# A change to a kernel

A Trainium2 kernel in raw Bass. Each change is traced through the code before it is run; then its result is given, and at the end why.

## The inputs

From the reference program:

~~~python
D_MODEL = 1024
BATCH = 1
SEQ = 512
DEPTH = 1
DEC_BATCH = 8
DEC_SEQ = 4
PAST_LEN = 1024
PAGE_SIZE = 128
HEAD_DIM = 64
CONV_CH = D_MODEL // 4
WINDOWS = (128, 512, 2048)
DILATIONS = (1, 4, 16)
N_DIL_GROUPS = len(WINDOWS)
HEADS_PER_GROUP = (D_MODEL - CONV_CH) // (N_DIL_GROUPS * HEAD_DIM)
N_ATTN_HEADS = N_DIL_GROUPS * HEADS_PER_GROUP
ATTN_WIDTH = N_ATTN_HEADS * HEAD_DIM
N_STEPS = WINDOWS[0] // DILATIONS[0]
N_KEYS = N_STEPS + 1
BLK = 128
CONV_K = 3
N_BUCKETS = 32
MAX_DISTANCE = WINDOWS[-1]
N_EXPERTS = 64
TOP_K = 8
N_ROUTE_GROUPS = 8
TOPK_GROUPS = 4
D_EXPERT = D_MODEL // 4
ROUTED_SCALE = 2.5
MOE_CHUNK = 512
RMS_EPS = 1e-6
N_PROJ = 3 * ATTN_WIDTH + 3 * CONV_CH
kernel_name = 'hymba_dilated_swa_shortconv_moe_step'
~~~

The reference program's inputs, by name, type and shape:

~~~text
x_prompt: float32 [1, 512, 1024]
x_sample: float32 [8, 4, 1024]
c_prompt: float32 [1, 1024]
c_sample: float32 [8, 1024]
cache_k_w128: float32 [1, 8, 128, 4, 64]
cache_v_w128: float32 [1, 8, 128, 4, 64]
cache_k_w512: float32 [1, 8, 512, 4, 64]
cache_v_w512: float32 [1, 8, 512, 4, 64]
cache_k_w2048: float32 [1, 8, 1024, 4, 64]
cache_v_w2048: float32 [1, 8, 1024, 4, 64]
state_conv: float32 [1, 8, 2, 256]
rel_bias: float32 [32, 12]
norm1_g: float32 [1, 1024]
norm2_g: float32 [1, 1024]
w_ada: float32 [1, 1024, 6144]
b_ada: float32 [1, 6144]
w_in: float32 [1, 1024, 3072]
q_norm_g: float32 [1, 64]
k_norm_g: float32 [1, 64]
conv_w: float32 [1, 3, 256]
w_o: float32 [1, 1024, 1024]
w_router: float32 [1, 1024, 64]
b_router: float32 [1, 64]
w_gate_e: float32 [1, 64, 1024, 256]
w_up_e: float32 [1, 64, 1024, 256]
w_down_e: float32 [1, 64, 256, 1024]
w_gate_s: float32 [1, 1024, 256]
w_up_s: float32 [1, 1024, 256]
w_down_s: float32 [1, 256, 1024]
~~~

## The kernel

This version passes the check below. Parts that the changes do not touch are left out, as marked.

~~~python
from contextlib import ExitStack
import numpy as np
import concourse.bass as bass
from concourse import mybir
F32 = mybir.dt.float32
BF16 = mybir.dt.bfloat16
I32 = mybir.dt.int32
ALU = mybir.AluOpType
ACT = mybir.ActivationFunctionType
AX = mybir.AxisListType.X
P = 128
D = 1024
KD = D // P
# ... lines 14 to 16 left out
B = 8
T = 4
NS = B * T
NTOK = SEQ + NS
TILES = 5
SAMPLE = 4
ORDER = [4, 0, 1, 2, 3]
# ... lines 24 to 27 left out
AW = G * GW
CC = 256
NE = 64
# ... lines 31 to 38 left out
ADA_W = 2048
ADA_R = SEC // ADA_W
ADA_C = ADA_W // 512
PJ_W = 384
WO_W = (384, 384, 256)
# ... lines 44 to 49 left out
KEYS = (128, 128, 64)
SEG = tuple(k + NS for k in KEYS)
SOFF = (0, SEG[0], SEG[0] + SEG[1])
SW = sum(SEG)
HROW = D + NE
# ... lines 55 to 167 left out
WIDE = [(g, b) for g in (1, 2) for b in range(B)]
VUNITS = [WIDE[0]]
for _k in range(B):
    VUNITS += [WIDE[_k + 1], (0, _k)]
VUNITS += WIDE[B + 1:]
# ... lines 173 to 177 left out
COPY_UNITS = (2, 5)
COPY_STEPS = range(4, 18, 2)
# ... lines 180 to 187 stand in the diff
    slots = [7, 3, 4, 5, 6, 8, 2, 1]
    chunks = NPROJ // PJ_W
    items += [("proj", 0)]
    slots += [0]
    for c in range(chunks):
        items += [("ada", KD + 2 * c), ("ada", KD + 2 * c + 1)]
        slots += [2, 9]
        if c + 1 < chunks:
# ... lines 196 to 202 stand in the diff
    k_prompt, v_prompt, k_sample, v_sample = (kp0, kp1, kp2), (vp0, vp1, vp2), (ks0, ks1, ks2), (vs0, vs1, vs2)
    k_cache = (a["cache_k_w128"], a["cache_k_w512"], a["cache_k_w2048"])
    v_cache = (a["cache_v_w128"], a["cache_v_w512"], a["cache_v_w2048"])
    mods_d = nc.dram_tensor("mods_d", [1 + B, SEC], F32, kind="Internal").ap()
    new_d = nc.dram_tensor("new_d", [3, NS, AW], F32, kind="Internal").ap()
    bias_d = nc.dram_tensor("bias_d", [G * H, NVEC * VL], F32, kind="Internal").ap()
    h2_d = nc.dram_tensor("h2_d", [TR, HROW], F32, kind="Internal").ap()
    y_d = nc.dram_tensor("y_d", [TR, D], F32, kind="Internal").ap()
    z_d = nc.dram_tensor("z_d", [TR, D], F32, kind="Internal").ap()
# ... lines 212 to 219 left out
    with ExitStack() as ctx:
# ... lines 221 to 241 left out
        m_vr = take(TILES * AW)
        m_kn = take(5 * PJ_W)
        m_mod = take(4 * D)
        m_smp = take(7 * D)
        m_att = take(3072)
# ... lines 247 to 253 stand in the diff
        qT, kT = at(m_qk, 6, NTOK), at(m_qk + 6 * NTOK, 6, NTOK)
        h2T = at(m_qk, KD, NTOK)
        hs = at(m_qk + KD * NTOK, 2, NTOK)
        v_r = at(m_vr, TILES, AW)
        kn = [at(m_kn + PJ_W * i, PJ_W) for i in range(3)]
        sq = [at(m_kn + PJ_W * (3 + i), PJ_W) for i in range(2)]
        wt = [at(m_kn + PJ_W * i, PJ_W) for i in range(2)]
        tb = [at(m_mod + NVEC * P * i, NVEC, P) for i in range(2)]
        vm = at(m_mod + 2 * NVEC * P, GW + B * 2 * T)
        headmask, fold = vm[:, 0:GW], vm[:, GW:].rearrange("p (b s t) -> p b s t", b=B, s=2)
        vmul = [at(m_mod + 2 * NVEC * P + GW + B * 2 * T + GW * i, GW) for i in range(2)]
        part = at(m_mod + 3200, PJ_W, parts=NS)
# ... lines 266 to 272 left out
        m2 = [[at(m_smp + D * (3 * s + i), D) for i in range(3)] for s in range(2)]
# ... lines 274 to 315 left out
        h2_row = [at(m_att + D * i, D) for i in range(2)]
        sg = at(m_cv, 2, NTOK)
        y_row = [at(m_cv + 2 * NTOK + D * i, D) for i in range(2)]
        RW = TILES * NE
        r_sc, r_sel, r_ma, r_mr, r_m, r_g, r_pos, r_t8, r_gt, r_eq = (at(m_vr + RW * i, RW) for i in range(10))
        m_r = m_vr + 10 * RW
        r_gs, r_rank, r_gmb = (at(m_r + 40 * i, 40) for i in range(3))
        r_den = at(m_r + 120, TILES)
# ... lines 324 to 327 left out
        r_mb = r_m.bitcast(BF16)[:, 0:RW]
        e_cmp, e_ge, e_late = r_mr[0:NE, 0:NE], r_sel[0:NE, 0:NE], r_ma
        pos = at(m_vr + 6 * RW, TILES, ROLES * ITERS)
        rT = at(m_vr + 8 * RW, TILES * P, parts=NE)
# ... lines 332 to 354 left out
        pb = [ctx.enter_context(nc.psum_tensor(f"pb{i}", [P, 512], F32)) for i in range(8)]
# ... lines 356 to 362 left out
        s_m1, s_m2, s_wr = sem("s_m1"), sem("s_m2"), sem("s_wr")
# ... lines 364 to 378 left out
        s_S, s_add, s_mx, s_ex, s_P, s_Tp, s_T, s_O, s_Oe = (sem(n) for n in (
            "s_S", "s_add", "s_mx", "s_ex", "s_P", "s_Tp", "s_T", "s_O", "s_Oe"))
        s_wo, s_wg, s_x1 = sem("s_wo"), sem("s_wg"), sem("s_x1")
        s_caches, s_newrows = sem("s_caches"), sem("s_newrows")
        s_vm, s_mask, s_fold = sem("s_vm"), sem("s_mask"), sem("s_fold")
        s_ss2, s_var2, s_sd2, s_h2, s_h2p, s_h2T = (sem(n) for n in (
# ... lines 385 to 387 left out
        s_lg, s_rz, s_sc, s_su, s_sg, s_hs, s_sd_, s_ysh, s_M, s_G, s_gw, s_rT, s_meta = (
            sem(n) for n in ("s_lg", "s_rz", "s_sc", "s_su", "s_sg", "s_hs", "s_sd_", "s_ysh", "s_M", "s_G", "s_gw",
                             "s_rT", "s_meta"))
        s_route, s_pick = sem("s_route"), sem("s_pick")
# ... lines 392 to 400 left out
        items, slots_of = ring_items()
# ... lines 402 to 405 left out
        for n, (kind, i) in enumerate(items):
# ... lines 407 to 417 left out
        def ring_uses(kind, i):
            return items.index((kind, i))
        def ada_after(c):
            return (1, 3) if c < 6 else (0, 1)
        def tok(j):
            return slice(P * j, P * j + (NS if j == SAMPLE else P))
        def nt(j):
            return NS if j == SAMPLE else P
# ... lines 426 to 434 left out
        def _(eng):
# ... lines 436 to 440 left out
            eng.dma_start(b_rows[:], b_ada).then_inc(s_in, 16)
            eng.dma_start(cst[:], a["k_cst"]).then_inc(s_cst, 16)
# ... lines 443 to 449 stand in the diff
                        eng.wait_ge(s_ada, i0 + 1)
# ... lines 451 to 457 stand in the diff
                        eng.wait_ge(s_cT, 1)
                    dst, src = slot[:, 0:ADA_W], w_ada[:, i % KD, ADA_W * (i // KD):ADA_W * (i // KD + 1)]
                elif kind == "proj":
                    dst = slot.rearrange("p (k n) -> p k n", k=KD)
                    src = w_in[:, :, PJ_W * i:PJ_W * (i + 1)]
                elif kind == "wo":
                    dst = slot[:, 0:KD * WO_W[i]].rearrange("p (k n) -> p k n", k=KD)
                    src = w_o[:, :, sum(WO_W[:i]):sum(WO_W[:i + 1])]
                elif kind == "sdown":
                    dst = slot[:, 0:2 * D].rearrange("p (k n) -> p k n", k=2)
                    src = a["w_down_s"].rearrange("z (k p) n -> p (z k) n", p=P)
                else:
# ... lines 470 to 476 stand in the diff
            for tt in range(TILES):
                eng.dma_start(h2_d[tok(tt), D:HROW], r_g[0:nt(tt), NE * tt:NE * (tt + 1)]).then_inc(s_gw, 16)
# ... lines 479 to 491 left out
            load_gu(1, first[1])
            load_dn(0, first[0])
# ... lines 494 to 501 stand in the diff
            eng.wait_ge(s_sd_, 2 * TILES)
            load_gu(3, first[3])
# ... lines 504 to 520 left out
            for tt in ORDER:
                eng.dma_start(yf[tt][0:nt(tt), :], y_d[tok(tt), :]).then_inc(s_yf[tt], 16)
                eng.dma_start(zf[tt][0:nt(tt), :], z_d[tok(tt), :]).then_inc(s_yf[tt], 16)
            for j, tt in enumerate(ORDER):
                eng.wait_ge(s_fin, j + 1)
                eng.dma_start(ys if tt == SAMPLE else yp[tt], yf[tt][0:nt(tt), :]).then_inc(s_yout, 16)
# ... lines 527 to 530 left out
        def _(eng):
# ... lines 532 to 537 left out
            eng.dma_start(gq[:], a["q_norm_g"].to_broadcast([P, DH])).then_inc(s_tables, 16)
            eng.dma_start(gk[:], a["k_norm_g"].to_broadcast([P, DH])).then_inc(s_tables, 16)
            eng.dma_start(br[:], a["b_router"].to_broadcast([P, NE])).then_inc(s_tables, 16)
            eng.wait_ge(s_bev, 5)
            eng.dma_start(bias_d, bv[:]).then_inc(s_bvw, 16)
            def mods_out(r):
                for c in range(ADA_C):
                    c0 = ADA_W * r + 512 * c
                    eng.dma_start(mods_d[:, c0:c0 + 512], msb[32 * c:32 * c + 1 + B, :]).then_inc(s_modw, 16)
# ... lines 547 to 594 left out
            eng.wait_ge(s_add, H)
# ... lines 596 to 598 left out
            eng.wait_ge(s_add, 2 * H)
# ... lines 600 to 691 left out
        def _(eng):
# ... lines 693 to 700 left out
            for q in range(9):
                c0 = 32 * (q % 4)
# ... lines 703 to 750 left out
            for c in range(8):
                for j, tt in enumerate(ORDER if c < 6 else range(3)):
                    n = nt(tt)
                    z = 5 * c + j if c < 6 else 30 + 3 * (c - 6) + j
                    whole = pb[z % 2][0:n, 0:PJ_W]
                    if z < 30 and tt == SAMPLE:
                        eng.wait_ge(s_part, c + 1)
                        whole = part
                    if z == 20:
                        eng.wait_ge(s_ada, 2 * KD)
                        eng.activation(msb[:], pb[5][:, :], ACT.Copy).then_inc(s_msb, 1)
                    if z < 20:
# ... lines 763 to 765 left out
                        eng.activation(sq[z % 2][0:n, :], whole, ACT.Square).then_inc(s_sq, 1)
                        eng.wait_ge(s_var, z + 1)
                        eng.activation(ssq[z % 2][0:n, :], ssq[z % 2][0:n, :], ACT.Sqrt).then_inc(s_sd, 1)
                    elif z < 30:
                        eng.wait_ge(s_pj, pj_done(z))
                        eng.activation(v_r[0:n, tt, PJ_W * (c - 4):PJ_W * (c - 3)], whole,
                                       ACT.Copy).then_inc(s_pjv, 1)
                    elif z < 34:
# ... lines 774 to 776 left out
                        eng.activation(dst[:, SEQ:NTOK], pb[2 + z % 2][:, 0:NS], ACT.Copy).then_inc(s_pjv, 1)
# ... lines 778 to 781 left out
                    if z in COPY_UNITS:
                        eng.dma_start(*copies[FIRST_COPIES + COPY_UNITS.index(z)]).then_inc(s_caches, 16)
# ... lines 784 to 789 left out
            eng.dma_start(new_d[2], v_r[0:NS, SAMPLE, :]).then_inc(s_vout, 16)
            copied = FIRST_COPIES + len(COPY_UNITS)
            eng.wait_ge(s_snew, 1)
            for o in range(2):
                eng.activation(stn[:].rearrange("p g (e o n) -> p o g e n", e=2, o=2)[:, o],
                               pb[6 + o][0:NS, 0:2 * NS * G].rearrange("p (g e n) -> p g e n", g=G, e=2),
                               ACT.Copy).then_inc(s_snT, 1)
            eng.wait_ge(s_snew, 2)
            eng.activation(cso[:], pb[5][0:18, 0:CC], ACT.Copy).then_inc(s_snT, 1)
# ... lines 799 to 803 left out
            for u in range(18):
                if u in COPY_STEPS:
                    eng.dma_start(*copies[copied + COPY_STEPS.index(u)]).then_inc(s_caches, 16)
# ... lines 807 to 811 left out
                if u >= 2:
# ... lines 813 to 815 left out
                    eng.activation(catT[hb:hb + DH, 0:6, P * r:P * (r + 1)].rearrange("p (g e) n -> p e g n", e=2)[:, h // 2],
                                   pb[6][hb:hb + DH, 0:G * P].rearrange("p (g n) -> p g n", g=G),
                                   ACT.Copy).then_inc(s_Oe, 1)
                if u == 1:
                    eng.wait_ge(s_sPTp, 1)
                    eng.activation(spT[:, 0:2, :], pb[7][:, 0:256].rearrange("p (a b) -> p a b", a=2), ACT.Copy)
                    eng.activation(spT[0:64, 2, :], pb[7][0:64, 256:384], ACT.Copy).then_inc(s_sPT, 1)
                if u == 2:
                    eng.wait_ge(s_sPTp, 2)
                    eng.activation(spT[0:NS, 3:6, :], pb[7][0:NS, 0:384].rearrange("p (a b) -> p a b", a=3),
                                   ACT.Copy).then_inc(s_sPT, 1)
                if 1 <= u <= 16:
# ... lines 828 to 833 left out
                    eng.activation(pT_t[i][:, 0:512], pb[4][:, :], ACT.Copy).then_inc(s_T, 1)
                    eng.wait_ge(s_Tp, 2 * u)
                    eng.activation(pT_t[i][:, 512:768], pb[5][:, 0:256], ACT.Copy).then_inc(s_T, 1)
            eng.wait_ge(s_fold, len(WIDE))
            for hh in range(2):
                o = pb[7][DH * hh:DH * (hh + 1), 0:384].rearrange("p (q s n) -> p s q n", q=6, s=2)[:, hh]
                eng.activation(catT[DH * hh:DH * (hh + 1), 0:6, SEQ:NTOK], o, ACT.Copy).then_inc(s_sO, 1)
# ... lines 841 to 843 left out
            for kv, dsts in ((1, k_sample), (2, v_sample)):
                for g in range(G):
                    eng.dma_start(dsts[g][0, :, WB[g] - T:, :, :].rearrange("b t h d -> b t (h d)"),
                                  new_d[kv].rearrange("(b t) n -> b t n", t=T)[:, :, GW * g:GW * (g + 1)]
# ... lines 848 to 885 stand in the diff
                for half in range(2):
                    u = 2 * j + half
                    eng.wait_ge(s_sd_, u + 1)
                    eng.activation(y_row[j % 2][0:nt(tt), 512 * half:512 * half + 512], pb[YB[u % 4]][0:nt(tt), :],
                                   ACT.Copy).then_inc(s_ysh, 1)
                eng.wait_ge(s_ysh, 2 * j + 2)
                eng.dma_start(y_d[tok(tt), :], y_row[j % 2][0:nt(tt), :]).then_inc(s_yw[j % 2], 16)
            def x_evac(t, i):
                eng.wait_ge(s_tp, 6 * i + 2 * t + 1)
                eng.activation(xT[t][:, 0:4, :], pb[4][:, :].rearrange("p (k n) -> p k n", k=4), ACT.Copy
# ... lines 896 to 903 left out
            with eng.Fori(0, groups) as i:
# ... lines 905 to 911 left out
                def y_evac(t):
                    eng.wait_ge(s_dn, 6 * i + 2 * t + 1)
                    eng.activation(yo[t][:, 0:512], pb[2][:, :], ACT.Copy).then_inc(s_ya, 1)
# ... lines 915 to 928 left out
        def _(eng):
            ident, flip = const("ident"), const("flip")
            def turn(dst, src, parts):
                return eng.transpose(dst, src, ident[0:parts, 0:parts])
# ... lines 933 to 936 left out
            for k in range(KD):
                last = turn(pb[6][:, 9 * k:9 * k + 9], csig[:, P * k:P * (k + 1)], 9)
            last.then_inc(s_cT, 1)
            turn(pb[6][:, 192:211], rows19[:, 0:P], 19)
            turn(pb[6][:, 211:230], rows19[:, P:CC], 19)
            turn(pb[6][:, 230:230 + KD], rows8[:, :], KD).then_inc(s_cT, 1)
# ... lines 943 to 957 left out
            for q in range(9):
                if q >= 4:
                    eng.wait_ge(s_bev, q - 3)
                c0 = 32 * (q % 4)
# ... lines 962 to 972 left out
            for g in range(G):
                for t in range(T):
                    c0 = SW * t + SOFF[g]
# ... lines 976 to 996 left out
            def quarters(bank, width, xT, w, done):
                for k in range(KD):
                    c0 = NS * (k % 4)
                    mm = eng.matmul(bank[c0:c0 + NS, 0:width], lhsT=xT[:, k, tok(SAMPLE)], rhs=w[:, k, :],
                                    start=(k < 4), stop=(k >= KD - 4))
                    if k >= KD - 4:
                        mm.then_inc(done, 1)
            def qk_turn(z):
# ... lines 1005 to 1009 left out
                for m in range(3):
                    to, rows = pb[2 + z % 2][:, n * m:n * (m + 1)], kn[z % 3][0:n, P * m:P * (m + 1)]
                    if z < 10 and tt != SAMPLE:
                        last = eng.matmul(to, lhsT=rows, rhs=flip, start=True, stop=True)
                    else:
                        last = turn(to, rows, n)
# ... lines 1016 to 1049 left out
            for h in (0, 2, 1, 3):
                for g in range(G):
                    hb, q = DH * (h % 2), 2 * g + h // 2
                    c0 = 2 * NS * g + NS * (h // 2)
# ... lines 1054 to 1062 left out
            for g in range(G):
                turn(pb[7][:, SOFF[g]:SOFF[g] + KEYS[g]], st[0:KEYS[g], g, :], KEYS[g])
                last = turn(pb[7][:, SOFF[g] + KEYS[g]:SOFF[g] + SEG[g]], stn[:, g, :], NS)
            last.then_inc(s_snew, 1)
# ... lines 1067 to 1079 left out
            def fold_values(m):
# ... lines 1081 to 1087 left out
                mm.then_inc(s_fold, 1)
            for u in range(18):
                if u >= 2:
                    eng.wait_ge(s_add, u - 1)
# ... lines 1092 to 1118 left out
                if u == 1:
                    eng.wait_ge(s_smx, 2)
                    for g in range(G):
                        last = turn(pb[7][0:KEYS[g], P * g:P * (g + 1)], sp[:, SOFF[g]:SOFF[g] + KEYS[g]], P)
                    last.then_inc(s_sPTp, 1)
                if u == 2:
                    eng.wait_ge(s_sPT, 1)
                    for g in range(G):
                        last = turn(pb[7][0:NS, P * g:P * (g + 1)], sp[:, SOFF[g] + KEYS[g]:SOFF[g] + SEG[g]], P)
                    last.then_inc(s_sPTp, 1)
# ... lines 1129 to 1158 left out
                            mm.then_inc(s_Tp, 1)
            fold_values(len(WIDE) - 1)
            eng.wait_ge(s_Oe, 16)
# ... lines 1162 to 1185 stand in the diff
                for k in range(KD):
# ... lines 1187 to 1203 stand in the diff
            eng.wait_ge(s_h2T, 2 * TILES)
            ring_in(n_g)
            ring_in(n_u)
            upper, ones = const("upper"), const("ones")
            def ranks():
                eng.wait_ge(s_M, 2)
                eng.wait_ge(s_hs, 1)
                for j in range(TILES):
                    eng.matmul(pb[3][0:NE, 0:NE], lhsT=onesb[:, 0:NE], rhs=r_mb[:, NE * j:NE * (j + 1)],
                               start=(j == 0), stop=(j == TILES - 1))
                for j in range(TILES):
                    mm = eng.matmul(pb[3][0:NE, NE:NE + 1], lhsT=r_mb[:, NE * j:NE * (j + 1)], rhs=onesb[:, 0:1],
                                    start=(j == 0), stop=(j == TILES - 1))
                mm.then_inc(s_route, 1)
                for k in range(TILES):
                    to = pb[k // 4][0:NE, P * (k % 4):P * (k % 4 + 1)]
                    for j in range(k + 1):
                        mm = eng.matmul(to, lhsT=r_mb[:, NE * j:NE * (j + 1)], rhs=upperb if j == k else onesb,
                                        start=(j == 0), stop=(j == k))
                mm.then_inc(s_route, 1)
            def served(lo, hi):
                at_ = NE if lo == 0 else 0
                eng.matmul(pb[3][at_:at_ + 1, P:P + NE], lhsT=const("iotacol", parts=NE), rhs=e_pick[:, lo:hi],
                           start=True, stop=True).then_inc(s_route, 1)
            def places():
                eng.wait_ge(s_rT, 1)
                for k in range(TILES):
                    to = pb[2][:, P * k:P * (k + 1)] if k < 4 else pb[6][:, 0:P]
                    eng.matmul(to, lhsT=rT[:, P * k:P * (k + 1)], rhs=e_pick, start=True, stop=False)
                    mm = eng.matmul(to, lhsT=ones[0:NE, :], rhs=e_from, start=False, stop=True)
# ... lines 1234 to 1245 stand in the diff
                                   start=(k == 0), stop=(k == KD - 1))
                    for k in range(KD):
# ... lines 1248 to 1260 stand in the diff
                    eng.wait_ge(s_ysh, u - 3)
                for f in range(2):
                    mm = eng.matmul(pb[YB[u % 4]][0:nt(tt), :], lhsT=hs[:, f, tok(tt)], rhs=wd[:, f, 512 * half:512 * half + 512],
                                    start=(f == 0), stop=(f == 1))
                mm.then_inc(s_sd_, 1)
            def slots(i):
                eng.wait_ge(s_oneh, i + 1)
                for t in range(ET):
                    for k in range(TILES):
# ... lines 1270 to 1284 stand in the diff
            def x_turn(t, i):
                eng.wait_ge(s_ga[t], 16 * i + 16)
                for k in range(KD):
                    mm = turn(pb[4 + k // 4][:, P * (k % 4):P * (k % 4 + 1)], xg[t][:, P * k:P * (k + 1)], P)
# ... lines 1289 to 1353 left out
        def _(eng):
            links = [0]
            def link(ins):
                links[0] += 1
                ins.then_inc(s_link, 1)
                eng.wait_ge(s_link, links[0])
# ... lines 1360 to 1370 left out
            eng.tensor_tensor(ts[:], pb[7][:, 0:SW], const("smask"), ALU.add).then_inc(s_ts, 1)
            eng.wait_ge(s_ss1, TILES)
            eng.tensor_scalar(ss1, ss1, 1.0 / D, EPS, ALU.mult, ALU.add).then_inc(s_var1, 1)
            eng.wait_ge(s_sd1, 1)
            link(eng.reciprocal(rs1, rs1))
            for j, tt in enumerate(ORDER):
# ... lines 1377 to 1379 left out
                eng.tensor_scalar(xn[j % 2][0:n, :], x_t[0:n, tt, :], rs1[0:n, tt:tt + 1], None, ALU.mult).then_inc(s_h, 1)
            eng.wait_ge(s_hTp, 2 * TILES + 1)
            rows_of = pb[5][:, :].rearrange("p (j c r) -> p j c r", j=4, c=ADA_C)
            for a_ in range(2):
                ks = slice(4 * a_, 4 * a_ + 4)
                eng.tensor_copy(shT[:, ks, :], rows_of[:, :, a_, 0:1 + B])
                last = eng.scalar_tensor_tensor(out=scT[:, ks, :], in0=rows_of[:, :, 2 + a_, 0:1 + B], scalar=1.0,
# ... lines 1387 to 1413 left out
            def add_parts(bank, width):
                link(eng.tensor_copy(part[:, 0:width], bank[0:NS, 0:width]))
                for c0 in (NS, 2 * NS, 3 * NS):
                    last = eng.tensor_tensor(part[:, 0:width], bank[c0:c0 + NS, 0:width], part[:, 0:width], ALU.add)
                    if c0 < 3 * NS:
                        link(last)
                return last
            scored = 0
            for c in range(8):
                for j, tt in enumerate(ORDER if c < 6 else range(3)):
# ... lines 1424 to 1431 left out
                    if z < 20:
                        i = z % 2
                        whole = part if tt == SAMPLE else pb[i][0:n, 0:PJ_W]
# ... lines 1435 to 1502 left out
            eng.tensor_reduce(snm, sp[:], AX, ALU.max, negate=True).then_inc(s_smx, 1)
# ... lines 1504 to 1511 left out
            def mask(m):
                if m >= 2:
                    eng.wait_ge(s_fold, m - 1)
                eng.tensor_tensor(vmul[m % 2], pb[2 * (m % 2) + 1][:, GW:2 * GW], headmask, ALU.mult).then_inc(s_mask, 1)
            eng.wait_ge(s_vm, 16)
            for u in range(18):
                if u >= 2:
                    eng.wait_ge(s_spv, SPV[VUNITS.index(WIDE[u - 2])])
                if u < 16:
# ... lines 1521 to 1530 left out
                    eng.tensor_tensor(sc_t[i][:, 512:768].rearrange("p (a b) -> p a b", a=2),
                                      hi[:, 0:256].rearrange("p (a b) -> p a b", a=2), tab[:, 7:9, :], ALU.add
                                      ).then_inc(s_add, 1)
                if 1 <= u <= 16:
                    norm(u - 1)
                if u < 16:
                    eng.wait_ge(s_add, u + 1)
                    eng.tensor_reduce(nmx[:, i:i + 1], sc_t[i][:], AX, ALU.max, negate=True).then_inc(s_mx, 1)
# ... lines 1539 to 1542 left out
            def inverse_rms(j):
                tt = ORDER[j]
                n = nt(tt)
                eng.wait_ge(s_ss2, j + 1)
                eng.tensor_scalar(ss2[0:n, tt:tt + 1], ss2[0:n, tt:tt + 1], 1.0 / D, EPS, ALU.mult, ALU.add
                                  ).then_inc(s_var2, 1)
                eng.wait_ge(s_sd2, j + 1)
                link(eng.reciprocal(rs2[0:n, tt:tt + 1], rs2[0:n, tt:tt + 1]))
                if j == 0:
                    eng.wait_ge(s_m2, 16 * 2 * (T + 1))
            def second_norm(j):
                tt = ORDER[j]
                n, s = nt(tt), int(tt == SAMPLE)
                if j >= 2:
                    eng.wait_ge(s_h2p, 2 * j - 2)
                    eng.wait_ge(s_h2w[j % 2], 16 * (j // 2))
                row = chunked(h2_row[j % 2][0:n, :])
                link(eng.scalar_tensor_tensor(out=row, in0=strided(x_t[0:n, tt, :]), scalar=rs2[0:n, tt:tt + 1],
# ... lines 1561 to 1592 stand in the diff
                return v.rearrange("p (k n) -> p k n", k=TILES)
            link(eng.tensor_tensor(r3(r_sel), r3(r_sc), br[:].unsqueeze(1).to_broadcast([P, TILES, NE]), ALU.add))
            for q in range(TILES * 8):
                last = eng.max(r_t8[:, 8 * q:8 * q + 8], r_sel[:, 8 * q:8 * q + 8])
            link(last)
            t8 = r_t8.rearrange("p (q n) -> p q n", n=8)
            link(eng.tensor_tensor(r_gs, t8[:, :, 0], t8[:, :, 1], ALU.add))
            gs = r_gs.rearrange("p (k g) -> p k g", k=TILES)
            other = gs.unsqueeze(2).to_broadcast([P, TILES, 8, 8])
# ... lines 1602 to 1606 left out
            link(eng.tensor_tensor(r3(r_eq), r3(r_eq), const("tri8").unsqueeze(1).to_broadcast([P, TILES, 64]), ALU.mult))
            link(eng.tensor_tensor(r_gt, r_gt, r_eq, ALU.add))
            link(eng.tensor_reduce(r_rank, r_gt.rearrange("p (q n) -> p q n", n=8), AX, ALU.add))
            link(eng.tensor_scalar(r_gmb, r_rank, 3.5, NEG, ALU.is_ge, ALU.mult))
            link(eng.tensor_tensor(r_ma.rearrange("p (q n) -> p q n", n=8), r_sel.rearrange("p (q n) -> p q n", n=8),
                                   r_gmb.unsqueeze(2).to_broadcast([P, TILES * 8, 8]), ALU.add))
            for k in range(TILES):
                last = eng.max(r_top[:, k, :], r_ma[:, NE * k:NE * (k + 1)])
            link(last)
# ... lines 1616 to 1626 stand in the diff
                eng.tensor_tensor(hs[:, f, 0:SEQ], pb[4 * f + 1][:, :], sg[:, f, 0:SEQ], ALU.mult)
# ... lines 1628 to 1640 stand in the diff
                                     op1=ALU.subtract)
            link(eng.scalar_tensor_tensor(out=e_kcol, in0=pb[3][0:NE, NE:NE + 1], scalar=float(NE),
                                          in1=const("iotacol", parts=NE), op0=ALU.mult, op1=ALU.subtract))
            link(eng.tensor_scalar(e_cmp, e_key, e_kcol, None, ALU.is_gt))
            link(eng.tensor_reduce(e_rank, e_cmp, AX, ALU.add))
            eng.memset(e_from, 0.0)
            eng.tensor_scalar(e_pick[:, 0:NE], iota[:, 0:NE], e_rank, None, ALU.is_equal).then_inc(s_pick, 1)
# ... lines 1648 to 1652 left out
            eng.tensor_reduce(e_units, e_small[:, 0:8], AX, ALU.add).then_inc(s_pick, 1)
            eng.wait_ge(s_route, 3)
# ... lines 1655 to 1657 left out
            eng.wait_ge(s_route, 4)
            begin = pb[2][0:NE, 0:1]
            unit = const("unit", parts=NE)
            eng.wait_ge(s_pick, 2)
            eng.tensor_scalar(e_small[0:1, :], iota[0:1, 0:QUART], float(ROLES), pb[2][0:1, 1:2], ALU.mult, ALU.is_lt)
            eng.tensor_tensor(e_end, begin, e_units, ALU.add)
# ... lines 1664 to 1667 left out
                                          op1=ALU.mult))
            link(eng.tensor_scalar(e_from[:, NE:P], unit, -float(UNIT), e_base, ALU.mult, ALU.add))
            eng.tensor_tensor(e_from[:, NE:P], e_from[:, NE:P], e_pick[:, NE:P], ALU.mult).then_inc(s_pick, 1)
# ... lines 1671 to 1676 stand in the diff
            eng.wait_ge(s_route, 6)
            table = pos.rearrange("p k (c h n) -> p k c h n", c=ROLES, h=2)
            for k0, nk, bank in ((0, 4, pb[2][:, :]), (4, 1, pb[6][:, 0:P])):
                got = bank.rearrange("p (k h u) -> p k h u", k=nk, h=2)
                last = e_late.rearrange("p (k u) -> p k u", k=TILES)[:, k0:k0 + nk]
# ... lines 1682 to 1684 left out
                link(eng.tensor_scalar(last, got[:, :, 1, :], UNIT - FAR, 4.0 * FAR, ALU.is_ge, ALU.mult))
                link(eng.tensor_tensor(table[:, k0:k0 + nk, :, 1, :], by_role(got[:, :, 1, :]), by_role(last), ALU.add))
            def one_hot(i):
                for c, lo, n, p0 in PLACES:
                    at_ = bass.ds(ITERS * c + i, 1) if not isinstance(i, int) else slice(ITERS * c + i, ITERS * c + i + 1)
                    last = eng.tensor_tensor(oneh[:, :, lo:lo + n], pos[:, :, at_].to_broadcast([P, TILES, n]),
                                             const("place")[:, p0:p0 + n].unsqueeze(1).to_broadcast([P, TILES, n]),
                                             ALU.is_equal)
                last.then_inc(s_oneh, 1)
# ... lines 1694 to 1696 left out
            def rows(i):
# ... lines 1698 to 1702 left out
                eng.tensor_tensor(ix, imt[:, 1, :], got[:, :, 1], ALU.add).then_inc(s_ix, 1)
# ... lines 1704 to 1709 left out
            def x_evac(t, i):
# ... lines 1711 to 1713 left out
                for c, lo, hi, _ in PARTS[t]:
                    at_ = bass.ds(ITERS * c + i, 1) if not isinstance(i, int) else slice(ITERS * c, ITERS * c + 1)
                    e = eng.value_load(meta[0:1, at_], min_val=0, max_val=NE - 1)
                    last = eng.tensor_copy(gcol[t][lo:hi, :], xg[t][lo:hi, bass.ds(e + D, 1)])
                last.then_inc(s_gc, 1)
# ... lines 1719 to 1768 left out
            for j, tt in enumerate(ORDER):
# ... lines 1770 to 1773 left out
                eng.tensor_tensor(yf[tt][0:n, :], yf[tt][0:n, :], x_t[0:n, tt, :], ALU.add).then_inc(s_fin, 1)
# ... lines 1775 to 1792 left out
~~~

## The check

Each version is built for the chip and then run in the instruction-level simulator with its race detector on. The run must end, and the outputs must be finite and agree with the reference within bounds. A version can fail by a data race, a semaphore race, a deadlock, NaN or inf, wrong values, a read of memory that it has not written, or a refusal by the build. The simulator fills memory that was never written with NaN and refuses most reads of bytes that still belong to an earlier tile. The race detector takes semaphore waits and drains, with what follows from them, as order. Queue order serves between TensorE's matmuls and transposes, except in the row-tile case below; on another engine it does not order a compute instruction's write after an earlier compute instruction's read, whatever the distance. It also counts as data races, when nothing orders them, two engines on one PSUM bank and 32-partition quadrant, reads included; two matmuls from different row tiles of one tiling mode into one bank and quadrant; and two Pool instructions in which different Q7 cores both read or both write the same 16 partitions, the cores being counted from each operand's start partition. A wait on an engine's compute instruction covers its earlier compute instructions. Most reads of SBUF or PSUM bytes last written under another tensor's name are refused, padding included.

## Change 1, to the kernel above

~~~diff
--- before.py
+++ after.py
@@ -180,8 +180,10 @@
 CONV = (14, 16)
 def pj_done(z):
     return z + 1 + 3 * min(z // 5 + 1, 6)
+WO_UNITS = [(0, j) for j in range(TILES)] + [(o, j) for j in range(TILES) for o in (1, 2)]
 def wo_done(u):
-    return u + 1 + 3 * (u // 5 + 1)
+    return u + 1 + 3 * sum(ORDER[j] == SAMPLE for _, j in WO_UNITS[:u + 1])
+NORMED = ((), (0,), (1,), (2,), (3, 4))
 YB = (0, 1, 4, 5)
 def ring_items():
     items = [("ada", k) for k in range(KD)]
@@ -196,7 +198,7 @@
             items += [("proj", c + 1)]
             slots += [(c + 1) % 2]
     items += [("wo", 0), ("wo", 1), ("wo", 2), ("sgate", 0), ("sup", 0), ("sdown", 0)]
-    slots += [0, 1, 2, 0, 1, 2]
+    slots += [0, 1, 2, 0, 10, 2]
     return items, slots
 def build(nc, a, out):
     (y_p, y_s, kp0, vp0, kp1, vp1, kp2, vp2, conv_p, ks0, vs0, ks1, vs1, ks2, vs2, conv_s) = out
@@ -247,7 +249,7 @@
         m_cv = take(3204)
         ring = [at(m_ring + SLOT * i, SLOT) for i in range(RING)]
         ring += [at(m, ADA_W) for m in (m_mod, m_mod + ADA_W, m_qk + NVEC * VL, m_qk + NVEC * VL + ADA_W, m_cv,
-                                        m_vr + 512, m_att)]
+                                        m_vr + 512, m_att, m_mod + HROW)]
         x_t = tensor(TILES, D)
         hT = at(m_hT, KD, NTOK)
         catT = at(m_hT, KD, NTOK)
@@ -443,7 +445,11 @@
             for r in range(DIL):
                 eng.dma_start(x_t[:, r, :], xp[r]).then_inc(s_x, 16)
             eng.dma_start(x_t[0:NS, SAMPLE, :], xs).then_inc(s_x, 16)
-            for n, (kind, i) in enumerate(items):
+            def ring_load(n):
+                kind, i = items[n]
+                if kind == "sup":
+                    eng.wait_ge(s_add, 16)
+                    eng.wait_ge(s_fold, len(WIDE))
                 if previous_in_slot(n) is not None:
                     k0, i0 = items[previous_in_slot(n)]
                     if k0 == "ada":
@@ -451,7 +457,7 @@
                     elif k0 == "proj":
                         eng.wait_ge(s_pj, pj_done(5 * i0 + 4 if i0 < 6 else 32 + 3 * (i0 - 6)))
                     else:
-                        eng.wait_ge(s_wo, wo_done(5 * i0 + 4))
+                        eng.wait_ge(s_wo, wo_done(WO_UNITS.index((i0, TILES - 1))))
                 slot = ring[slots_of[n]]
                 if kind == "ada":
                     if slots_of[n] == 9:
@@ -470,7 +476,12 @@
                     dst = slot[:, 0:KD * FE].rearrange("p (k n) -> p k n", k=KD)
                     src = a["w_gate_s" if kind == "sgate" else "w_up_s"].rearrange("z (p k) n -> p (z k) n", p=P)
                 eng.dma_start(dst, src).then_inc(s_ring[slots_of[n]], 16)
+            last = ring_uses("sdown", 0)
+            for n in range(last):
+                ring_load(n)
             for j, tt in enumerate(ORDER):
+                if j == TILES - 1:
+                    ring_load(last)
                 eng.wait_ge(s_h2, j + 1)
                 eng.dma_start(h2_d[tok(tt), 0:D], h2_row[j % 2][0:nt(tt), :]).then_inc(s_h2w[j % 2], 16)
             eng.wait_ge(s_G, 1)
@@ -494,8 +505,8 @@
             eng.wait_ge(s_zw, 16)
             eng.wait_ge(s_sca, 32)
             eng.wait_ge(s_scb, 16 * ZW)
+            eng.wait_ge(s_su, 4)
             load_dn(1, first[1])
-            eng.wait_ge(s_su, 4)
             load_gu(2, first[2])
             load_dn(2, first[2])
             load_dn(3, first[3])
@@ -848,38 +859,44 @@
                                   ).then_inc(s_newrows, 16)
             for copy in copies[copied + len(COPY_STEPS):]:
                 eng.dma_start(*copy).then_inc(s_caches, 16)
-            for j, tt in enumerate(ORDER):
-                eng.wait_ge(s_x1, 10 + j + 1)
+            def squares(j):
+                tt = ORDER[j]
+                eng.wait_ge(s_x1, WO_UNITS.index((2, j)) + 1)
                 if j:
                     eng.wait_ge(s_ss2, j)
                 eng.activation(junk[0:nt(tt), :], x_t[0:nt(tt), tt, :], ACT.Square,
                                accum_out=ss2[0:nt(tt), tt:tt + 1]).then_inc(s_ss2, 1)
                 eng.wait_ge(s_var2, j + 1)
                 eng.activation(rs2[0:nt(tt), tt:tt + 1], ss2[0:nt(tt), tt:tt + 1], ACT.Sqrt).then_inc(s_sd2, 1)
-            eng.wait_ge(s_rz, 1)
-            def sigmoid(j):
+            def turned(j):
                 tt = ORDER[j]
-                eng.wait_ge(s_lg, j + 1)
-                eng.activation(r_sc[0:nt(tt), NE * tt:NE * (tt + 1)], pb[4 + j % 2][0:nt(tt), 0:NE], ACT.Sigmoid
-                               ).then_inc(s_sc, 1)
-            for j, tt in enumerate(ORDER):
                 n = nt(tt)
                 for half in range(2):
                     eng.wait_ge(s_h2p, 2 * j + half + 1)
                     eng.activation(h2T[:, 4 * half:4 * half + 4, tok(tt)],
                                    pb[2 + half][:, 0:4 * n].rearrange("p (k n) -> p k n", k=4),
                                    ACT.Copy).then_inc(s_h2T, 1)
-                if j:
-                    sigmoid(j - 1)
+            def sigmoid(j):
+                tt = ORDER[j]
+                eng.wait_ge(s_lg, j + 1)
+                eng.activation(r_sc[0:nt(tt), NE * tt:NE * (tt + 1)], pb[4 + j % 2][0:nt(tt), 0:NE], ACT.Sigmoid
+                               ).then_inc(s_sc, 1)
+            for j in range(TILES):
+                squares(j)
+                for i in NORMED[j]:
+                    turned(i)
+                    if i:
+                        if i == 1:
+                            eng.wait_ge(s_rz, 1)
+                        sigmoid(i - 1)
             sigmoid(TILES - 1)
             for f in range(2):
-                if f:
-                    eng.wait_ge(s_route, 2)
-                    eng.activation(rT[:, 0:512], pb[0][0:NE, :], ACT.Copy)
-                    eng.activation(rT[:, 512:TILES * P], pb[1][0:NE, 0:P], ACT.Copy).then_inc(s_rT, 1)
                 eng.wait_ge(s_su, 2 * f + 1)
                 eng.activation(sg[:, f, 0:SEQ], pb[4 * f][:, :], ACT.Silu)
                 eng.activation(sg[:, f, SEQ:NTOK], pb[4 * f + 2][:, 0:NS], ACT.Silu).then_inc(s_sg, 1)
+            eng.wait_ge(s_route, 2)
+            eng.activation(rT[:, 0:512], pb[0][0:NE, :], ACT.Copy)
+            eng.activation(rT[:, 512:TILES * P], pb[1][0:NE, 0:P], ACT.Copy).then_inc(s_rT, 1)
             for j, tt in enumerate(ORDER):
                 if j >= 2:
                     eng.wait_ge(s_yw[j % 2], 16 * (j // 2))
@@ -1162,24 +1179,34 @@
             eng.wait_ge(s_sO, 2)
             eng.wait_ge(s_conv, 4)
             eng.wait_ge(s_add, 16)
-            for o in range(3):
+            def project(u):
+                o, j = WO_UNITS[u]
+                tt = ORDER[j]
                 n = ring_uses("wo", o)
                 ring_in(n)
                 w = ring[slots_of[n]][:, 0:KD * WO_W[o]].rearrange("p (k n) -> p k n", k=KD)
-                for j, tt in enumerate(ORDER):
-                    u = 5 * o + j
-                    if u >= 2:
-                        eng.wait_ge(s_wg, u - 1)
-                    if tt == SAMPLE:
-                        quarters(pb[u % 2], WO_W[o], catT, w, s_wo)
-                        continue
-                    for k in range(KD):
-                        mm = eng.matmul(pb[u % 2][0:nt(tt), 0:WO_W[o]], lhsT=catT[:, k, tok(tt)], rhs=w[:, k, :],
-                                        start=(k == 0), stop=(k == KD - 1))
-                    mm.then_inc(s_wo, 1)
-            eng.wait_ge(s_wr, 16)
+                if u >= 2:
+                    eng.wait_ge(s_wg, u - 1)
+                if tt == SAMPLE:
+                    quarters(pb[u % 2], WO_W[o], catT, w, s_wo)
+                    return
+                for k in range(KD):
+                    mm = eng.matmul(pb[u % 2][0:nt(tt), 0:WO_W[o]], lhsT=catT[:, k, tok(tt)], rhs=w[:, k, :],
+                                    start=(k == 0), stop=(k == KD - 1))
+                mm.then_inc(s_wo, 1)
+            def second_turn(j):
+                n = nt(ORDER[j])
+                eng.wait_ge(s_h2, j + 1)
+                for k in range(KD):
+                    if k % 4 == 0 and j:
+                        eng.wait_ge(s_h2T, 2 * j - 1 + k // 4)
+                    mm = turn(pb[2 + k // 4][:, n * (k % 4):n * (k % 4 + 1)], h2_row[j % 2][0:n, P * k:P * (k + 1)], n)
+                    if k % 4 == 3:
+                        mm.then_inc(s_h2p, 1)
             def router(j):
                 tt = ORDER[j]
+                if j == 0:
+                    eng.wait_ge(s_wr, 16)
                 eng.wait_ge(s_h2T, 2 * j + 2)
                 if j >= 2:
                     eng.wait_ge(s_sc, j - 1)
@@ -1187,17 +1214,15 @@
                     mm = eng.matmul(pb[4 + j % 2][0:nt(tt), 0:NE], lhsT=h2T[:, k, tok(tt)], rhs=wr[:, k, :],
                                     start=(k == 0), stop=(k == KD - 1))
                 mm.then_inc(s_lg, 1)
-            for j, tt in enumerate(ORDER):
-                n = nt(tt)
-                eng.wait_ge(s_h2, j + 1)
-                for k in range(KD):
-                    if k % 4 == 0 and j:
-                        eng.wait_ge(s_h2T, 2 * j - 1 + k // 4)
-                    mm = turn(pb[2 + k // 4][:, n * (k % 4):n * (k % 4 + 1)], h2_row[j % 2][0:n, P * k:P * (k + 1)], n)
-                    if k % 4 == 3:
-                        mm.then_inc(s_h2p, 1)
-                if j:
-                    router(j - 1)
+            for u in range(TILES):
+                project(u)
+            for j in range(TILES):
+                project(TILES + 2 * j)
+                project(TILES + 2 * j + 1)
+                for i in NORMED[j]:
+                    second_turn(i)
+                    if i:
+                        router(i - 1)
             router(TILES - 1)
             n_g, n_u, n_d = (ring_uses(k, 0) for k in ("sgate", "sup", "sdown"))
             eng.wait_ge(s_wg, 15)
@@ -1234,12 +1259,8 @@
                 mm.then_inc(s_route, 1)
             for f in range(2):
                 if f:
-                    ranks()
                     eng.wait_ge(s_sc, TILES)
                 for q, n in ((0, n_g), (1, n_u)):
-                    if f and q:
-                        eng.wait_ge(s_pick, 1)
-                        served(0, NE)
                     w = ring[slots_of[n]][:, 0:KD * FE].rearrange("p (k n) -> p k n", k=KD)
                     for k in range(KD):
                         eng.matmul(pb[4 * f + q][:, :], lhsT=w[:, k, P * f:P * (f + 1)], rhs=h2T[:, k, 0:SEQ],
@@ -1248,13 +1269,15 @@
                         mm = eng.matmul(pb[4 * f + q + 2][:, 0:NS], lhsT=w[:, k, P * f:P * (f + 1)],
                                         rhs=h2T[:, k, SEQ:NTOK], start=(k == 0), stop=(k == KD - 1))
                     mm.then_inc(s_su, 1)
+            ranks()
+            eng.wait_ge(s_pick, 1)
+            served(0, NE)
             eng.wait_ge(s_pick, 2)
             eng.matmul(pb[2][0:NE, 0:1], lhsT=upper[0:NE, 0:NE], rhs=e_units, start=True, stop=True)
             eng.matmul(pb[2][0:1, 1:2], lhsT=ones[0:NE, 0:1], rhs=e_units, start=True, stop=True
                        ).then_inc(s_route, 1)
             ring_in(n_d)
             wd = ring[slots_of[n_d]][:, 0:2 * D].rearrange("p (k n) -> p k n", k=2)
-            eng.wait_ge(s_hs, 2)
             def shared_down(u):
                 tt, half = ORDER[u // 2], u % 2
                 if u >= 4:
@@ -1270,15 +1293,16 @@
                         mm = eng.matmul(pb[7][:, 2 * P + 3 * t:2 * P + 3 * t + 3], lhsT=oneh[:, k, P * t:P * (t + 1)],
                                         rhs=slotb[:, 3 * k:3 * k + 3], start=(k == 0), stop=(k == TILES - 1))
                 mm.then_inc(s_im, 1)
+            eng.wait_ge(s_pick, 3)
+            served(NE, P)
+            eng.wait_ge(s_sg, 2)
+            places()
+            eng.wait_ge(s_hs, 2)
             for u in range(10):
                 shared_down(u)
-                if u == 0:
-                    eng.wait_ge(s_pick, 3)
-                    served(NE, P)
-                    places()
-                if u == 5:
+                if u == 3:
                     slots(0)
-                if u == 8:
+                if u == 6:
                     eng.wait_ge(s_ix, 1)
                     slots(1)
             eng.wait_ge(s_ysh, 10)
@@ -1561,32 +1585,36 @@
                                               in1=strided(m2[s][1][0:n, :]), op0=ALU.mult, op1=ALU.mult))
                 eng.tensor_tensor(row, row, strided(m2[s][2][0:n, :]), ALU.add).then_inc(s_h2, 1)
             eng.wait_ge(s_g1, 16 * (T + 1))
-            for o in range(3):
-                c0, w = sum(WO_W[:o]), WO_W[o]
-                for j, tt in enumerate(ORDER):
-                    u, n, s = 5 * o + j, nt(tt), int(tt == SAMPLE)
-                    eng.wait_ge(s_wo, wo_done(u))
-                    whole = pb[u % 2][0:n, 0:w]
-                    if s:
-                        link(add_parts(pb[u % 2], w))
-                        whole = part[:, 0:w]
-                    eng.tensor_tensor(wt[u % 2][0:n, 0:w], whole, m2[s][0][0:n, c0:c0 + w], ALU.mult).then_inc(s_wg, 1)
-                    eng.wait_ge(s_wg, u + 1)
-                    eng.tensor_tensor(x_t[0:n, tt, c0:c0 + w], x_t[0:n, tt, c0:c0 + w], wt[u % 2][0:n, 0:w], ALU.add
-                                      ).then_inc(s_x1, 1)
-                    if u in (12, 13):
-                        inverse_rms(u - 12)
-                        second_norm(u - 12)
+            def gated_sum(u):
+                o, j = WO_UNITS[u]
+                c0, w, tt = sum(WO_W[:o]), WO_W[o], ORDER[j]
+                n, s = nt(tt), int(tt == SAMPLE)
+                eng.wait_ge(s_wo, wo_done(u))
+                whole = pb[u % 2][0:n, 0:w]
+                if s:
+                    link(add_parts(pb[u % 2], w))
+                    whole = part[:, 0:w]
+                eng.tensor_tensor(wt[u % 2][0:n, 0:w], whole, m2[s][0][0:n, c0:c0 + w], ALU.mult).then_inc(s_wg, 1)
+                eng.wait_ge(s_wg, u + 1)
+                eng.tensor_tensor(x_t[0:n, tt, c0:c0 + w], x_t[0:n, tt, c0:c0 + w], wt[u % 2][0:n, 0:w], ALU.add
+                                  ).then_inc(s_x1, 1)
+            for u in range(TILES):
+                gated_sum(u)
             eng.wait_ge(s_vout, 16 * (DIL * G + 1))
             link(eng.memset(r_mb, 0.0))
             eng.tensor_copy(onesb, const("ones"))
             link(eng.scalar_tensor_tensor(out=upperb, in0=const("ident"), scalar=-FAR, in1=const("upper"), op0=ALU.mult,
                                           op1=ALU.add))
             eng.memset(r_sc, 0.0).then_inc(s_rz, 1)
-            for j in range(2, TILES):
-                inverse_rms(j)
-            for j in range(2, TILES):
-                second_norm(j)
+            for j in range(TILES):
+                gated_sum(TILES + 2 * j)
+                if j:
+                    inverse_rms(j - 1)
+                gated_sum(TILES + 2 * j + 1)
+                if j:
+                    second_norm(j - 1)
+            inverse_rms(TILES - 1)
+            second_norm(TILES - 1)
             link(eng.tensor_copy(slotb[:, 0:15], const("slot")[:, 0:15]))
             eng.wait_ge(s_sc, TILES)
             def r3(v):
@@ -1616,11 +1644,6 @@
             for k in range(TILES):
                 last = eng.match_replace(r_mr[:, NE * k:NE * (k + 1)], r_top[:, k, :], r_ma[:, NE * k:NE * (k + 1)], 2 * NEG)
             link(last)
-            eng.tensor_tensor(r_mb[:, 0:SAMPLE * NE], r_ma[:, 0:SAMPLE * NE], r_mr[:, 0:SAMPLE * NE], ALU.not_equal
-                              ).then_inc(s_M, 1)
-            eng.tensor_tensor(r_mb[0:NS, SAMPLE * NE:RW], r_ma[0:NS, SAMPLE * NE:RW], r_mr[0:NS, SAMPLE * NE:RW],
-                              ALU.not_equal).then_inc(s_M, 1)
-            eng.wait_ge(s_M, 2)
             def shared_mul(f):
                 eng.wait_ge(s_su, 2 * f + 2)
                 eng.wait_ge(s_sg, f + 1)
@@ -1628,13 +1651,11 @@
                 eng.tensor_tensor(hs[:, f, SEQ:NTOK], pb[4 * f + 3][:, 0:NS], sg[:, f, SEQ:NTOK], ALU.mult
                                   ).then_inc(s_hs, 1)
             shared_mul(0)
-            link(eng.tensor_tensor(r_g, r_sc, r_mb, ALU.mult))
-            link(eng.tensor_reduce(r_den, r3(r_g), AX, ALU.add))
-            link(eng.tensor_scalar(r_den, r_den, 1e-30, None, ALU.max))
-            link(eng.reciprocal(r_den, r_den))
-            link(eng.tensor_scalar(r_den, r_den, 2.5, None, ALU.mult))
-            eng.tensor_tensor(r3(r_g), r3(r_g), r_den.unsqueeze(2).to_broadcast([P, TILES, NE]), ALU.mult
-                              ).then_inc(s_G, 1)
+            eng.tensor_tensor(r_mb[:, 0:SAMPLE * NE], r_ma[:, 0:SAMPLE * NE], r_mr[:, 0:SAMPLE * NE], ALU.not_equal
+                              ).then_inc(s_M, 1)
+            eng.tensor_tensor(r_mb[0:NS, SAMPLE * NE:RW], r_ma[0:NS, SAMPLE * NE:RW], r_mr[0:NS, SAMPLE * NE:RW],
+                              ALU.not_equal).then_inc(s_M, 1)
+            eng.wait_ge(s_M, 2)
             iota = const("iota", parts=NE)
             eng.wait_ge(s_route, 1)
             eng.scalar_tensor_tensor(out=e_key, in0=pb[3][0:NE, 0:NE], scalar=float(NE), in1=iota[:, 0:NE], op0=ALU.mult,
@@ -1671,6 +1692,13 @@
             link(eng.tensor_reduce(e_iters[0:1, :], e_small[0:1, :], AX, ALU.add))
             link(eng.tensor_scalar(meta[0:1, P:P + 1], e_iters[0:1, :], float(QUART), None, ALU.add))
             shared_mul(1)
+            link(eng.tensor_tensor(r_g, r_sc, r_mb, ALU.mult))
+            link(eng.tensor_reduce(r_den, r3(r_g), AX, ALU.add))
+            link(eng.tensor_scalar(r_den, r_den, 1e-30, None, ALU.max))
+            link(eng.reciprocal(r_den, r_den))
+            link(eng.tensor_scalar(r_den, r_den, 2.5, None, ALU.mult))
+            eng.tensor_tensor(r3(r_g), r3(r_g), r_den.unsqueeze(2).to_broadcast([P, TILES, NE]), ALU.mult
+                              ).then_inc(s_G, 1)
             eng.wait_ge(s_route, 5)
             eng.tensor_copy(ids[:, :, 1, :], pb[3][0:1, P:P + NE].rearrange("p (c n) -> p c n", c=ROLES)
                             ).then_inc(s_meta, 1)
~~~

### Trace

1. Hunks in order.
- `WO_UNITS`, `wo_done`, `NORMED`: output-projection units become (0,0..4), then (1,j),(2,j) per token tile.
- `slots`: "sup" moves from slot 1 to slot 10; `ring` gains `m_mod + HROW`.
- SP: `ring_load`, with waits on `s_add` and `s_fold` for "sup"; "sdown" is loaded at j = 4 of the `h2_d` loop; `s_su` wait moves before `load_dn(1)`.
- ACT: `squares`, `turned`, `sigmoid` interleaved; the `rT` copies follow both Silu pairs.
- PE: `project`, `second_turn`, `router` interleaved; `ranks` and `served(0, NE)` follow both f passes; `places` precedes `shared_down`; `slots` come earlier.
- DVE: `gated_sum` with norms interleaved; `shared_mul(0)` before the mask; `r_g` after `shared_mul(1)`.

2. Does `wo_done` match `s_wo`? ORDER[0] is SAMPLE, so sample units are 0, 5 and 6, each adding 4 through `quarters`; the others add 1. After u=0: 4; u=4: 8; u=5: 12; u=6: 16; u=14: 24. The formula gives 1+3=4, 5+3=8, 6+6=12, 7+9=16, 15+9=24. Closed.

3. Banks and scratch: `project(u)` uses `pb[u % 2]` and waits `s_wg >= u - 1`, hence for unit u-2's multiply. `wt[u % 2]` is rewritten two units later; the wait `s_wg >= u + 2` in unit u+1 covers unit u's add, an earlier DVE instruction. Units 5 and 6 both use `part`: unit 6's copy comes after `eng.wait_ge(s_wg, 6)`, which covers unit 5's read. Closed.

4. Do the interleaved streams deadlock? `squares(j)` waits `s_x1 >= 7 + 2j`.
- j=0: 7, met after unit 6. DVE does unit 7, then `inverse_rms(0)`, waiting `s_ss2 >= 1`, supplied. ACT's `s_var2 >= 1` and DVE's `s_sd2 >= 1` follow in turn.
- j=1: DVE does unit 8 and `second_norm(0)`. PE `second_turn(0)` waits `s_h2 >= 1`, then projects 9 and 10. ACT is in `squares(1)` (9), needing `inverse_rms(1)` after unit 9; unit 9 needs only `second_turn(0)` passed. ACT `turned(0)` follows.
- j=2: PE `second_turn(1)` waits `s_h2 >= 2` and `s_h2T >= 1`, 2; `turned(0)` supplies both. `router(0)` needs `s_h2T >= 2`. ACT `squares(2)` waits `s_x1 >= 11` and `inverse_rms(2)` after unit 11; PE reaches 11 after `router(0)`.
- j=3: `second_turn(2)` needs `s_h2 >= 3` and `s_h2T >= 3`, from `turned(1)`; `router(1)` needs 4. ACT `sigmoid(0)` needs `s_rz`, incremented after unit 4.
- j=4: `inverse_rms(3)` follows unit 13, and PE reached 13 after `router(1)`. `inverse_rms(4)` needs `squares(4)`, behind `turned(2)` and `sigmoid(1)`, both already fed. Then PE `second_turn(3)`, `router(2)` (`s_sc >= 1`), `second_turn(4)` (`s_h2T >= 7`, from `turned(3)`), `router(3)` (`s_sc >= 2`), `router(4)` (`s_sc >= 3`): each has its producer earlier on ACT. No cycle among printed lines.

5. SP: can its ring loads block `h2_d` writes that `second_norm(2)` waits on? "sgate" waits `s_wo >= 8`, met after unit 4. "sup" waits `s_add >= 16` and `s_fold >= 16`; both precede PE's first `project`. The j=0..3 writes follow, giving `s_h2w[0] = 32` and `s_h2w[1] = 32`. `second_norm(4)` needs `s_h2w[0] >= 32`, met before `ring_load(last)`. "sdown" waits `s_wo >= 24`, unit 14, which needs only `s_wg >= 13`. Closed.

6. Slot 10 covers m_mod+1088 to m_mod+3136; `KD * FE` is 2048 if FE is 256, equal to `ADA_W`. `part` starts at 3200, outside. `tb` is read by the DVE adds, covered by `s_add >= 16`. `vm` and `vmul` are read by DVE and PE for the folds, covered by `s_fold >= 16`. Later, `load_dn(1)` waits `s_su >= 4`, the last reads of both shared weights. The addresses of `load_gu(0)`, `load_gu(1)`, `load_dn(0)` and `junk`, and the length of `s_ring`, are in lines left out. No printed line shows a clash.

7. Early norm writes. `h2_row` and `h2T` replace attention storage; PE projects only after `s_Oe`, `s_sO` and the final folds, so those readers are done. `second_turn` takes `pb[2]` and `pb[3]`; `s_mask` readers precede `s_fold`. DVE's `r_mb` and `r_sc` memsets over `v_r` wait for `s_vout`, and PE's reads are covered by `s_wo`. `sigmoid(0)` waits `s_rz`, so the zero fill precedes its write. `s_wr` has its wait in `router(0)`; what its DMA waits for is left out.

8. PSUM in the shared expert. f=0 uses pb0–3 after `s_wg >= 15` and `s_h2T >= 10`; f=1 uses pb4–7 after `s_sc >= 5`. `ranks` writes pb0, pb1 and pb3 after `s_hs >= 1`, which covers `shared_mul(0)` (pb1, pb3) and, through `s_sg >= 1`, Silu's reads of pb0 and pb2. The `e_units` matmuls into pb2 follow too. The Trainium skill's PSUM page makes any two engines on one bank and quadrant a collision, so each reader matters.

9. `places` writes pb2 and pb6. DVE's pb2 reads precede `s_pick` 3, waited for. ACT's pb6 read precedes `s_sg` 2, waited for just before `places`. `places` waits `s_rT >= 1`, so ACT's pb0 and pb1 reads end before `shared_down(0)` writes pb0. pb4 and pb5 are freed by `s_hs >= 2`. `slots(0)` uses pb7, whose reader `shared_mul(1)` is covered by that wait as well.

10. Do the route counts hold? `ranks` gives 1 and 2, `served(0, NE)` 3, the unit sums 4, `served(NE, P)` 5, `places` 6. DVE waits them in this order; `r_g` sits between 4 and 5 and needs no PE work beyond `shared_mul(1)`. ACT runs both Silus, then waits `s_route >= 2`. Neither Silu needs `ranks` any longer. Closed.

11. Does late `r_g` read overwritten bytes? Between mask and `r_g`, printed writes go to `r_mr` (`e_cmp`), `r_sel` (`e_ge`) and `rT` (regions 8 and 9). `r_sc` is region 0, `r_mb` lies in `r_m`, `r_g` is region 5. `e_late` over `r_ma` is written after `s_route` 6. The homes of `e_key` and `e_small` are left out. SP still waits `s_G` before writing gates.

12. `slots(0)` after u=3 and `slots(1)` after u=6: `one_hot(0)` follows `s_route` 6, already issued by PE before `shared_down`. `slots(1)` waits `s_ix >= 1`, so DVE's read of pb7 is over. DVE's full order there is partly left out; nothing printed ties it to `s_sd_`.

13. No fault is found in the printed lines. The riskiest new access is the "sup" load over `tb` and `vmul`, closed by the waits on `s_add` and `s_fold`, with `s_su` guarding the later reuse. The remaining doubt is unseen addresses and the unseen `wr` load. The forecast is a pass.

Verdict before the run: it passes the check (chance of passing: 77 in 100).

### Result

The version passed the check. It also gave the right result on a Trainium2 chip.

## Why change 1 passed

A near version failed with a data race:

~~~text
PsumBankConflict: PSUM bank conflict (core 0): PE WRITE(pb4) and the earlier Activation READ(pb4) both use PSUM bank 4, partitions 0-31, and nothing orders them: the earlier instruction is Activation instruction #278 and engine PE is only synchronized with Activation instructions through #276.
Prior Instruction I-1239 : ACT Activation wait:S[s_lg]>=5 out=[dt.float32@mem_set+20288:[[53100, 128], [1, 64]]] in=[dt.float32@pb4_set:[[512, 128], [1, 64]], 0, 1, 0] func=ActivationFunctionType.Sigmoid  update:S[s_sc]++1
[cut]
~~~

From that version to this one:

~~~diff
--- before.py
+++ after.py
@@ -1259,4 +1259,6 @@
                 mm.then_inc(s_route, 1)
             for f in range(2):
+                if f:
+                    eng.wait_ge(s_sc, TILES)
                 for q, n in ((0, n_g), (1, n_u)):
                     w = ring[slots_of[n]][:, 0:KD * FE].rearrange("p (k n) -> p k n", k=KD)
~~~

The likeliest place to break was PSUM bank 4, shared by the router logits and the second half of the shared expert. `sigmoid(4)` reads `pb[4 + j % 2]`, which is pb4, and the f = 1 matmuls write pb4 to pb7. The line that keeps them apart is `eng.wait_ge(s_sc, TILES)` under `if f:`. It waits for all five sigmoids.

In the kernel before the change this wait had a second guard: `ranks()` ran first and waited `s_M >= 2`, which DVE raises only after its own `s_sc` wait. The change moves `ranks()` below both passes, so the `s_sc` wait became the only guard.

The near version lacks it. The message names the read with `wait:S[s_lg]>=5` and `update:S[s_sc]++1`, instruction #278, with PE synchronized only through #276. By the printed ACT order, #276 is likely `turned(4)`'s second copy, which PE's `s_h2T >= 10` covers. `sigmoid(3)` and `sigmoid(4)` follow it, and `router(4)` waits only `s_sc >= 3`. The PE write is likely the first f = 1 matmul.

The rule comes from the message and the check. The Trainium skill's PSUM page states the same collision for the chip, where the near version was not run.

The trace in hindsight. Step 8 decided it: "f=1 uses pb4–7 after `s_sc >= 5`" is the wait that the near version lacks, although step 13 ranked another access as riskiest. Step 5, "needs only `s_wg >= 13`", is false: `project(14)` also calls `ring_in(n)` and stands behind `second_turn(2)` and `router(1)` on PE. The load still cannot stall, since SP first waits `s_h2 >= 4`, which follows unit 14. Step 10, "DVE waits them in this order", is false as printed: DVE waits 1, 3, 4, 5 and 6, and ACT waits 2. Step 11's list of printed writes is wrong: no printed line writes `e_ge`, while `hs`, `e_pick`, `e_from` and `meta` are also written between the mask and `r_g`. Steps 6, 7, 11 and 12 left doubts on left-out lines (addresses, the `wr` load, DVE order). The pass settles these for the simulator, and the chip gave the right result.

To carry over. When a block is moved later on one engine, list the waits that leave with it, and check that each PSUM bank written in its old place is still guarded against the last reader on another engine.
